# Opening split of the first weight block and first activation rows divided between ScalarE and VectorE, with a shorter TensorE warm-up

A Trainium2 kernel in Tile, reviewed for correctness before it was run.

## The reference

~~~python
import jax, jax.numpy as jnp
from jax import lax
import numpy as np
D_MODEL = 1024
BATCH = 1
SEQ = 256
DEPTH = 2
CHUNK = 64
N_MIXERS = 2
N_CONV_LAYERS = (DEPTH + 1) // 2
N_MLA_LAYERS = DEPTH // 2
D_FF = 2816
FFN_RES_WEIGHT = 0.5
CONV_WIDTH = 31
N_HEADS = 8
QK_NOPE = 128
QK_ROPE = 64
V_HEAD = 128
Q_LORA = 512
KV_LORA = 256
ROPE_THETA = 10000.0
Q_BLOCK = 128
RMS_EPS = 1e-6
POS_OFFSET_MAX = 65536
kernel_name = "hybrid_conformer_conv_mla_macaron"
def rmsnorm(x, g):
    xf = x.astype(jnp.float32)
    y = xf * lax.rsqrt(jnp.mean(xf * xf, axis=-1, keepdims=True) + RMS_EPS) * g.astype(jnp.float32)
    return y.astype(x.dtype)
def swiglu_ffn(h, w1, w3, w2):
    return (jax.nn.silu(h @ w1) * (h @ w3)) @ w2
def conv_module(h, w_pw1, w_dw, g_norm, w_pw2):
    u = h @ w_pw1
    a, b = jnp.split(u, 2, axis=-1)
    u = a * jax.nn.sigmoid(b)
    u = lax.conv_general_dilated(
        u, w_dw[:, None, :].astype(u.dtype), window_strides=(1,),
        padding=[(CONV_WIDTH - 1, 0)],
        dimension_numbers=("NWC", "WIO", "NWC"),
        feature_group_count=D_MODEL)
    u = jax.nn.silu(rmsnorm(u, g_norm))
    return u @ w_pw2
def apply_rope(x, cos, sin):
    half = x.shape[-1] // 2
    xf = x.astype(jnp.float32)
    x1, x2 = xf[..., :half], xf[..., half:]
    out = jnp.concatenate([x1 * cos - x2 * sin, x2 * cos + x1 * sin], axis=-1)
    return out.astype(x.dtype)
def mla(h, positions, w_a, g_q, g_kv, w_uq, w_ukv, w_o):
    a = h @ w_a
    c_q = rmsnorm(a[..., :Q_LORA], g_q)
    c_kv = rmsnorm(a[..., Q_LORA:Q_LORA + KV_LORA], g_kv)
    k_rope = a[..., Q_LORA + KV_LORA:]
    q = jnp.einsum("bsc,chd->bshd", c_q, w_uq)
    q_nope, q_rope = q[..., :QK_NOPE], q[..., QK_NOPE:]
    kv = jnp.einsum("bsc,chd->bshd", c_kv, w_ukv)
    k_nope, v = kv[..., :QK_NOPE], kv[..., QK_NOPE:]
    inv_freq = ROPE_THETA ** (-2.0 * jnp.arange(QK_ROPE // 2, dtype=jnp.float32) / QK_ROPE)
    ang = positions.astype(jnp.float32)[..., None] * inv_freq
    cos, sin = jnp.cos(ang), jnp.sin(ang)
    q_rope = apply_rope(q_rope, cos[:, :, None, :], sin[:, :, None, :])
    k_rope = apply_rope(k_rope, cos, sin)
    seq = h.shape[1]
    scale = (QK_NOPE + QK_ROPE) ** -0.5
    chunk_id = jnp.arange(seq) // CHUNK
    outs = []
    for blk in range(seq // Q_BLOCK):
        q0, q1 = blk * Q_BLOCK, (blk + 1) * Q_BLOCK
        s = (jnp.einsum("bqhd,bkhd->bhqk", q_nope[:, q0:q1], k_nope[:, :q1],
                        preferred_element_type=jnp.float32)
             + jnp.einsum("bqhr,bkr->bhqk", q_rope[:, q0:q1], k_rope[:, :q1],
                          preferred_element_type=jnp.float32)) * scale
        mask = chunk_id[q0:q1, None] >= chunk_id[None, :q1]
        s = jnp.where(mask[None, None], s, -jnp.inf)
        p = jax.nn.softmax(s, axis=-1).astype(v.dtype)
        outs.append(jnp.einsum("bhqk,bkhd->bqhd", p, v[:, :q1]))
    o = jnp.concatenate(outs, axis=1)
    return o.reshape(o.shape[0], seq, N_HEADS * V_HEAD) @ w_o
def setup_inputs(seed: int = 0) -> dict:
    key = jax.random.key(seed)
    ks = jax.random.split(key, 24)
    f32 = jnp.float32
    def w(k, shape, fan_in):
        return jax.random.normal(k, shape, f32) * (fan_in ** -0.5)
    def gain(k, shape):
        return 1.0 + 0.02 * jax.random.normal(k, shape, f32)
    x = jax.random.normal(ks[0], (BATCH, SEQ, D_MODEL), f32)
    offset = jax.random.randint(ks[1], (BATCH, 1), 0, POS_OFFSET_MAX, dtype=jnp.int32)
    positions = offset + jnp.arange(SEQ, dtype=jnp.int32)[None, :]
    return {
        "x": x,
        "positions": positions,
        "ffn_norm1": gain(ks[2], (DEPTH, D_MODEL)),
        "ffn1_w1": w(ks[3], (DEPTH, D_MODEL, D_FF), D_MODEL),
        "ffn1_w3": w(ks[4], (DEPTH, D_MODEL, D_FF), D_MODEL),
        "ffn1_w2": w(ks[5], (DEPTH, D_FF, D_MODEL), D_FF),
        "mix_norm": gain(ks[6], (DEPTH, D_MODEL)),
        "ffn_norm2": gain(ks[7], (DEPTH, D_MODEL)),
        "ffn2_w1": w(ks[8], (DEPTH, D_MODEL, D_FF), D_MODEL),
        "ffn2_w3": w(ks[9], (DEPTH, D_MODEL, D_FF), D_MODEL),
        "ffn2_w2": w(ks[10], (DEPTH, D_FF, D_MODEL), D_FF),
        "conv_w_pw1": w(ks[11], (N_CONV_LAYERS, D_MODEL, 2 * D_MODEL), D_MODEL),
        "conv_w_dw": w(ks[12], (N_CONV_LAYERS, CONV_WIDTH, D_MODEL), CONV_WIDTH),
        "conv_norm": gain(ks[13], (N_CONV_LAYERS, D_MODEL)),
        "conv_w_pw2": w(ks[14], (N_CONV_LAYERS, D_MODEL, D_MODEL), D_MODEL),
        "mla_w_a": w(ks[15], (N_MLA_LAYERS, D_MODEL, Q_LORA + KV_LORA + QK_ROPE), D_MODEL),
        "mla_q_norm": gain(ks[16], (N_MLA_LAYERS, Q_LORA)),
        "mla_kv_norm": gain(ks[17], (N_MLA_LAYERS, KV_LORA)),
        "mla_w_uq": w(ks[18], (N_MLA_LAYERS, Q_LORA, N_HEADS, QK_NOPE + QK_ROPE), Q_LORA),
        "mla_w_ukv": w(ks[19], (N_MLA_LAYERS, KV_LORA, N_HEADS, QK_NOPE + V_HEAD), KV_LORA),
        "mla_w_o": w(ks[20], (N_MLA_LAYERS, N_HEADS * V_HEAD, D_MODEL), N_HEADS * V_HEAD),
        "final_norm": gain(ks[21], (D_MODEL,)),
    }
def reference(x, positions, ffn_norm1, ffn1_w1, ffn1_w3, ffn1_w2, mix_norm, ffn_norm2,
              ffn2_w1, ffn2_w3, ffn2_w2, conv_w_pw1, conv_w_dw, conv_norm, conv_w_pw2,
              mla_w_a, mla_q_norm, mla_kv_norm, mla_w_uq, mla_w_ukv, mla_w_o, final_norm):
    h = x
    for i in range(DEPTH):
        h = h + FFN_RES_WEIGHT * swiglu_ffn(rmsnorm(h, ffn_norm1[i]), ffn1_w1[i], ffn1_w3[i], ffn1_w2[i])
        m = rmsnorm(h, mix_norm[i])
        j = i // N_MIXERS
        if i % N_MIXERS == 0:
            h = h + conv_module(m, conv_w_pw1[j], conv_w_dw[j], conv_norm[j], conv_w_pw2[j])
        else:
            h = h + mla(m, positions, mla_w_a[j], mla_q_norm[j], mla_kv_norm[j],
                        mla_w_uq[j], mla_w_ukv[j], mla_w_o[j])
        h = h + FFN_RES_WEIGHT * swiglu_ffn(rmsnorm(h, ffn_norm2[i]), ffn2_w1[i], ffn2_w3[i], ffn2_w2[i])
    return rmsnorm(h, final_norm)
_drawn_inputs = setup_inputs
def setup_inputs(seed=0):
    import zlib
    import numpy as np
    out = dict(_drawn_inputs(seed))
    spreads = {}
    factors = {'ffn_norm1': 4.755,
     'mix_norm': 4.206,
     'ffn_norm2': 5.764,
     'conv_norm': 3.963,
     'mla_q_norm': 8.0,
     'mla_kv_norm': 8.0,
     'final_norm': 2.762}
    for name, (base, spread) in spreads.items():
        noise = np.random.default_rng([zlib.crc32(name.encode()), seed]).standard_normal(out[name].shape)
        drawn = base * np.exp(spread * noise) if base else spread * noise
        out[name] = __import__('jax').numpy.asarray(drawn.astype(out[name].dtype))
    for name, factor in factors.items():
        out[name] = (out[name] * factor).astype(out[name].dtype)
    return out
~~~

## The kernel before

This version passed the check below.

Parts that the change does not touch are left out, as marked.

~~~python
import math
from contextlib import ExitStack
import numpy as np
import concourse.bass as bass
import concourse.tile as tile
from concourse import mybir
from concourse.masks import make_identity
from concourse._compat import with_exitstack
F32 = mybir.dt.float32
F32R = mybir.dt.float32r
BF16 = mybir.dt.bfloat16
I32 = mybir.dt.int32
AF = mybir.ActivationFunctionType
ALU = mybir.AluOpType
AX = mybir.AxisListType
P = 128
D = 1024
S = 256
NT = S // P
KT = D // P
DFF = 2816
NF = DFF // P
HB = 2048
CHUNK = 64
TAPS = 31
PAD = TAPS - 1
H = 8
NOPE = 128
ROPE = 64
VH = 128
QL = 512
KVL = 256
THETA = 10000.0
EPS = 1e-6
RAW_BUFS = 3
W_BUFS = 4
WARM = 23
PIECES = 2
BEHIND = 6
CONV_DVE = ((0, 0, 31), (2, 0, 31), (4, 0, 31), (5, 0, 31), (7, 0, 13))
CONV_POOL = ((1, 0, 31), (3, 0, 31), (6, 0, 19))
CONV_PE = ((6, 19, 31), (7, 13, 31))
CONV_FIRST = (0, 1)
CONV_LAST = (6, 7)
CONV_ORDER = (0, 2, 1, 4, 3, 5, 6, 7)
CONV_PLAIN = 4
SCALE = float((NOPE + ROPE) ** -0.5)
GCOL = {}
_n = 0
for _name, _w in (("ffn1_0", 8), ("ffn1_1", 8), ("mix_0", 8), ("mix_1", 8), ("ffn2_0", 8),
                  ("ffn2_1", 8), ("conv", 8), ("q", 4), ("kv", 2)):
    GCOL[_name] = _n
    _n += _w
NG = _n
def _parts(x, n, bits):
    out = []
    for _ in range(n):
        e = math.frexp(x)[1] - bits
        p = math.floor(x * 2.0 ** -e) * 2.0 ** e
        out.append(p)
        x -= p
    return out + [x]
@with_exitstack
def trunk(ctx: ExitStack, tc: tile.TileContext, x, xt, pos, invf, gains, gfin, wdw,
          f1w13, f1w2, f2w13, f2w2, cw1, cw2, wa, wuq, wukv, wo, out):
    nc = tc.nc
    const = ctx.enter_context(tc.tile_pool(name="const", bufs=1))
    rawp = ctx.enter_context(tc.tile_pool(name="raw", bufs=RAW_BUFS))
    wp = ctx.enter_context(tc.tile_pool(name="w", bufs=W_BUFS))
    xp = ctx.enter_context(tc.tile_pool(name="x", bufs=1))
    tmp = ctx.enter_context(tc.tile_pool(name="tmp", bufs=2))
    small = ctx.enter_context(tc.tile_pool(name="small", bufs=4))
    dram = ctx.enter_context(tc.tile_pool(name="dram", bufs=1, space=bass.MemoryType.DRAM))
    ps = ctx.enter_context(tc.tile_pool(name="ps", bufs=1, space=bass.MemoryType.PSUM))
    n_uid = [0]
    def uid(s):
        n_uid[0] += 1
        return f"{s}_{n_uid[0]}"
    BANKS = {"A": 4, "B": 3, "C": 1}
    def bank(tag, name):
        return ps.tile([P, 512], F32, tag=tag, name=uid(name), bufs=BANKS[tag])
    blocks = []
    conv_block = {}
    for i in range(2):
        for w13, w2 in ((f1w13, f1w2), (f2w13, f2w2)):
            for cc_ in range(5):
                for m in range(2):
                    blocks += [w13[i, m, 2 * cc_ + a_] for a_ in range(2)]
            blocks += [w13[i, a_, 10] for a_ in range(2)]
            blocks += [w2[i, a_] for a_ in range(NF // 2)]
            if w13 is f1w13:
                if i == 0:
                    for m in (-1, -2, 0, 1, 2, 3, 4, 5, 6, 7, -3, -4):
                        w = cw2[-m - 1] if m < 0 else cw1[m]
                        blocks += [w if -2 <= m < 0 else ("whole", w)]
                        conv_block[m] = len(blocks) - 1
                else:
                    blocks += [wa[0], wa[1], wa[2][:, :1280], wa[3][:, :1280]]
                    blocks += [wuq[2], wuq[0], wukv[0], wukv[1], wuq[1]]
                    blocks += [wo[a_] for a_ in range(H // 2)]
    loaded = []
    n_used = [0]
    ahead_of = {}
    def order(ins, first):
        tc.add_manual_dep(ins.ins, first.name, mybir.DependencyInfo(
            mybir.DependencyClass.NoSync, mybir.DependencyReason.DATA), reason="order")
    def behind(ins):
        for first in ahead_of.get(ins.ins.engine, [])[-BEHIND:]:
            order(ins, first)
    def load(src, pieces=1):
        if isinstance(src, tuple):
            raw = rawp.tile([P, HB], F32, tag="raw", name=uid("raw"))
            nc.sync.dma_start(raw, src[1])
            return raw
        n = src.shape[-1]
        raw = rawp.tile([P, HB], F32, tag="raw", name=uid("raw"))
        hi = wp.tile([P, HB], F32R, tag="hi", name=uid("hi"))
        lo = wp.tile([P, HB], F32R, tag="lo", name=uid("lo"))
        if len(loaded) < 7:
            for i in range(pieces if len(loaded) < 4 else 1):
                c = slice(i * n // pieces, (i + 1) * n // pieces) if len(loaded) < 4 else slice(n)
                fetch(raw[:, c], src[:, c])
        else:
            nc.sync.dma_start(raw[:, :n], src)
        for i in range(pieces):
            c = slice(i * n // pieces, (i + 1) * n // pieces)
            behind(nc.scalar.copy(hi[:, c], raw[:, c]))
            behind(nc.vector.tensor_sub(lo[:, c], raw[:, c], hi[:, c].bitcast(F32)))
        return hi, lo
    def urgent(f):
        def g(*args, **kw):
            traced = nc.cur_bb.bb.instructions
            n = len(traced)
            with tc.high_priority():
                r = f(*args, **kw)
            last = {ins.engine: ins for ins in traced[n:]}
            for engine, ins in last.items():
                ahead_of.setdefault(engine, []).append(ins)
            return r
        return g
    def load_ahead(ahead=W_BUFS - 2):
        load_to(min(len(blocks), n_used[0] + ahead))
    def load_to(last):
        while len(loaded) < last:
            loaded.append(load(blocks[len(loaded)], PIECES))
    def weights(n=1, more=True):
        out = []
        for _ in range(n):
            n_used[0] += 1
            if more:
                load_ahead()
            else:
                load_ahead(0)
            out.append(loaded[n_used[0] - 1])
        return out
    G = const.tile([P, NG], F32, name="G")
    h = [const.tile([P, D], F32, name=f"h{tb}") for tb in range(NT)]
    xk = const.tile([P, KT, S], F32, name="xk")
    nc.scalar.dma_start(xk[:, :1], xt[:, :1])
    nc.scalar.dma_start(G, gains)
    first_raw = [rawp.tile([P, HB], F32, tag="raw", name=uid("raw")) for _ in range(2)]
    first_dma = []
    def fetch(to, src):
        dma = nc.sync.dma_start(to, src)
        if first_dma:
            order(dma, first_dma[-1].ins)
        first_dma.append(dma)
    for k in range(KT):
        c = slice(k % 4 * 512, k % 4 * 512 + 512)
        fetch(first_raw[k // 4][:, c], blocks[k // 4][:, c])
        if k % 2 == 0:
            kx = slice(1, 2) if k == 0 else slice(k, k + 2)
            fetch(xk[:, kx], xt[:, kx])
    ident = const.tile([P, P], F32, name="ident")
    make_identity(nc, ident)
    neghalf = const.tile([P, 1], F32, name="neghalf")
    nc.gpsimd.memset(neghalf, -0.5)
    eps = const.tile([P, 1], F32, name="eps")
    nc.gpsimd.memset(eps, EPS)
    nc.scalar.activation(const.tile([P, 1], F32, name="silu"), neghalf, AF.Silu)
    still = const.tile([P, 256], BF16, name="still")
    nc.vector.memset(still, 0.0)
    def keep_warm(n, tag="C", after=None):
        b = bank(tag, "warm")
        for _ in range(n):
            mm = nc.tensor.matmul(b[:, :256], still[:, :P], still, start=True, stop=True)
            if after is not None:
                order(mm, after.ins)
    keep_warm(WARM)
    def mm3(o, ah, al, bh, bl, start, stop, after=()):
        mm = nc.tensor.matmul(o, ah, bl, start=start, stop=False)
        for a in after:
            order(mm, a.ins)
        nc.tensor.matmul(o, ah, bh, start=False, stop=False)
        return nc.tensor.matmul(o, al, bh, start=False, stop=stop)
    def some(o, kinds, ah, al, bh, bl, start, stop):
        for n, kind in enumerate(kinds):
            mm = nc.tensor.matmul(o, al if kind == "x" else ah, bl if kind == "l" else bh,
                                  start=start and n == 0, stop=stop and n == len(kinds) - 1)
        return mm
    def tbs(tb):
        return slice(tb * P, (tb + 1) * P)
    def rstd(src, n, name, scale_in=1.0, after=()):
        ss = small.tile([P, 2], F32, tag="ss", name=uid("ss"))
        for i in range(2):
            squares(ss, src, n, i, scale_in, after if i else ())
        return power(ss, n, name)
    def squares(ss, src, n, i, scale_in=1.0, after=()):
        nh = n // 2
        junk = tmp.tile([P, 512], F32, tag="s", name=uid("junk"))
        sq = nc.scalar.activation(junk[:, :nh], src[:, i * nh:(i + 1) * nh], AF.Square, scale=scale_in,
                                  accum_out=ss[:, i:i + 1])
        for a in after:
            order(sq, a.ins)
    def power(ss, n, name):
        ms = small.tile([P, 2], F32, tag="ms", name=uid("ms"))
        nc.gpsimd.tensor_tensor(ms[:, 0:1], ss[:, 0:1], ss[:, 1:2], op=ALU.add)
        nc.gpsimd.tensor_scalar(ms[:, 1:2], ms[:, 0:1], 1.0 / n, EPS, op0=ALU.mult, op1=ALU.add)
        r = small.tile([P, 1], F32, tag="r", name=uid(name))
        nc.gpsimd.tensor_tensor(r, ms[:, 1:2], neghalf, op=ALU.pow)
        return r
    def transposed(src, q, n, after=(), turned=None):
        b = bank("B", "tp")
        for j in range(n):
            tp = nc.tensor.transpose(b[:, j * P:(j + 1) * P], src[:, (q + j) * P:(q + j + 1) * P], ident)
            if turned is not None:
                turned.append(tp)
            for a in after:
                order(tp, a.ins)
        return b
    @urgent
    def split_rows(src, q, n, gcol, dh, dl, tb, after=(), low_after=(), turned=None):
        b = transposed(src, q, n, after, turned)
        for j in range(n):
            k = q + j
            g = G[:, gcol + k:gcol + k + 1]
            high = nc.scalar.activation(dh[:, k, tbs(tb)], b[:, j * P:(j + 1) * P], AF.Copy, scale=g)
        for j in range(n):
            k = q + j
            g = G[:, gcol + k:gcol + k + 1]
            low = nc.vector.scalar_tensor_tensor(dl[:, k, tbs(tb)], b[:, j * P:(j + 1) * P], g,
                                                 dh[:, k, tbs(tb)].bitcast(F32), op0=ALU.mult, op1=ALU.subtract)
            for a in low_after:
                order(low, a.ins)
        return high
    class Norm:
        def __init__(self, gname, half=False):
            self.col = GCOL[gname]
            self.half = half
            self.whole = False
            self.xh = xp.tile([P, KT, S], F32R, tag="Xh", name=uid("Xh"))
            self.xl = xp.tile([P, KT, S], F32R, tag="Xl", name=uid("Xl"))
            self.r = [None] * NT
            self.rh = [None] * NT
            self.turned = ()
            self.between = None
        def part(self, tb, q, after=(), low_after=()):
            turned = self.between if tb == 1 else self.turned if q == 0 and self.turned == [] else None
            self.high = split_rows(h[tb], 4 * q, 4, self.col, self.xh, self.xl, tb, after, low_after, turned)
        @urgent
        def rms(self, tb):
            self.r[tb] = rstd(h[tb], D, "R", after=self.turned and (self.first_high,) if tb == 0 else ())
            if self.half:
                r = small.tile([P, 1], F32, tag="rh", name=uid("rh"))
                nc.gpsimd.tensor_scalar(r, self.r[tb], 0.5, None, op0=ALU.mult)
                self.rh[tb] = r
        def early(self, i):
            if i == 1:
                self.part(0, 0)
                self.first_high = self.high
            elif i == 2:
                self.part(0, 1)
                self.rms(0)
            elif i == 3:
                self.part(1, 0)
        def late(self):
            if not self.whole:
                self.part(1, 1)
                self.rms(1)
    @urgent
    def first_rows(X):
        act_last = dve_last = None
        for i in range(2):
            loaded.append((wp.tile([P, HB], F32R, tag="hi", name=uid("hi")),
                           wp.tile([P, HB], F32R, tag="lo", name=uid("lo"))))
        for k in range(KT):
            c = slice(k % 4 * 512, k % 4 * 512 + 512)
            raw = first_raw[k // 4][:, c]
            hi, lo = (w[:, c] for w in loaded[k // 4])
            g = G[:, X.col + k:X.col + k + 1]
            on_act = [nc.vector.tensor_copy(hi, raw) if k == 0 else nc.scalar.copy(hi, raw),
                      nc.scalar.activation(X.xh[:, k, :], xk[:, k, :], AF.Copy, scale=g)]
            on_dve = [nc.vector.tensor_sub(lo, raw, hi.bitcast(F32)),
                      nc.vector.scalar_tensor_tensor(X.xl[:, k, :], xk[:, k, :], g, X.xh[:, k, :].bitcast(F32),
                                                     op0=ALU.mult, op1=ALU.subtract)]
            if k == 0:
                on_dve.insert(0, on_act.pop(0))
            for ins in on_act:
                if act_last is not None:
                    order(ins, act_last.ins)
                act_last = ins
            for ins in on_dve:
                if dve_last is not None:
                    order(ins, dve_last.ins)
                dve_last = ins
    class Plain:
        def __init__(self, gname, act):
            self.col = GCOL[gname]
            self.x = xp.tile([P, KT, S], F32, tag="Xh", name=uid("Xp"))
            self.ss = [small.tile([P, 2], F32, tag="ss", name=uid("ss")) for _ in range(NT)]
            self.turned = []
            self.dg = [xp.tile([P, P], F32, tag=f"dR{tb}", name=uid("dR")) for tb in range(NT)]
        @urgent
        def half(self, tb, i):
            squares(self.ss[tb], h[tb], D, i)
            if tb == 0 and i == 1:
                nc.scalar.activation(small.tile([P, 1], F32, tag="silu", name="sigm"), self.ss[0][:, 1:], AF.Sigmoid)
        @urgent
        def diagonal(self, tb):
            r = power(self.ss[tb], D, "R")
            nc.vector.tensor_scalar(self.dg[tb], ident, r, None, op0=ALU.mult)
        @urgent
        def turn(self, tb, q, after=()):
            b = bank("B", "tp")
            for j in range(4):
                mm = nc.tensor.matmul(b[:, j * P:(j + 1) * P], h[tb][:, (4 * q + j) * P:(4 * q + j + 1) * P],
                                      self.dg[tb], start=True, stop=True)
                for a in after:
                    order(mm, a.ins)
                self.turned.append(mm)
            for j in range(4):
                k = 4 * q + j
                g = G[:, self.col + k:self.col + k + 1]
                if j % 2 == 0:
                    nc.scalar.activation(self.x[:, k, tbs(tb)], b[:, j * P:(j + 1) * P], AF.Copy, scale=g)
                else:
                    nc.vector.tensor_scalar(self.x[:, k, tbs(tb)], b[:, j * P:(j + 1) * P], g, None, op0=ALU.mult)
        def early(self, i):
            self.half(i // 2, i % 2)
            if i % 2 == 1:
                self.diagonal(i // 2)
            if i == 2:
                for q in range(2):
                    self.turn(0, q)
        def late(self, after):
            for q in range(2):
                self.turn(1, q, after)
    class Final:
        def __init__(self, act):
            self.act = act
            self.gf = act.tile([P, D], F32, tag="gf", name="gf")
            nc.sync.dma_start(self.gf, gfin.partition_broadcast(P))
            self.e = [None] * NT
            self.n = [0] * NT
            self.y = {}
        def piece(self, tb, c):
            n = c.stop - c.start
            t = self.act.tile([P, 512], F32, tag="hg", name=uid("hg"), bufs=4)
            q = small.tile([P, 1], F32, tag="fq", name=uid("fq"))
            junk = tmp.tile([P, 512], F32, tag="s", name=uid("junk"))
            nc.scalar.activation(junk[:, :n], h[tb][:, c], AF.Square, scale=D ** -0.5, accum_out=q)
            nc.vector.tensor_mul(t[:, :n], h[tb][:, c], self.gf[:, c])
            self.y.setdefault(tb, []).append((c, t))
            self.n[tb] += n
            if self.n[tb] < D:
                e = small.tile([P, 1], F32, tag="fe", name=uid("fe"))
                nc.gpsimd.tensor_scalar(e, q, EPS if self.e[tb] is None else self.e[tb], None, op0=ALU.add)
                self.e[tb] = e
                return
            r = small.tile([P, 1], F32, tag="r", name=uid("R"))
            m = small.tile([P, 1], F32, tag="ms", name=uid("ms"))
            nc.gpsimd.tensor_tensor(m, q, self.e[tb], op=ALU.add)
            nc.gpsimd.tensor_tensor(r, m, neghalf, op=ALU.pow)
            for i, (c, t) in enumerate(self.y[tb]):
                t = t[:, :c.stop - c.start]
                if i == 0:
                    nc.scalar.activation(t, t, AF.Copy, scale=r)
                else:
                    nc.vector.tensor_scalar(t, t, r, None, op0=ALU.mult)
                (nc.scalar, nc.sync, nc.sync)[i].dma_start(out[tbs(tb), c], t)
    class Rows:
        def __init__(self, zh, zl, nk, last=False):
            self.zh, self.zl, self.nk, self.last = zh, zl, nk, last
            self.o = {(tb, d): bank("A", "o") for tb in range(NT) for d in range(2)}
        def mm(self, part, i, tb, d, o, f0, f1, o0=0, o1=512, after=(), after_last=()):
            hi, lo = part
            for j in range(2):
                f = 2 * i + j
                c = slice(j * D + d * 512 + o0, j * D + d * 512 + o1)
                mm = mm3(o, self.zh[:, f, tbs(tb)], self.zl[:, f, tbs(tb)], hi[:, c], lo[:, c], f == f0,
                         f == f1 - 1, [*after, *after_last] if j else after)
            return mm
        def block(self, i):
            part, = weights()
            for tb in range(NT):
                for d in range(2):
                    apart = self.last and (tb, d) == (1, 1)
                    self.mm(part, i, tb, d, self.o[tb, d], 0, self.nk - (4 if apart else 0))
        def finish(self, rh, make_next, act):
            nb = self.nk // 2
            parts = weights(2)
            def add(tb, c, o):
                if rh is None:
                    nc.vector.tensor_add(h[tb][:, c], o, h[tb][:, c])
                else:
                    nc.vector.scalar_tensor_tensor(h[tb][:, c], o, rh[tb], h[tb][:, c],
                                                   op0=ALU.mult, op1=ALU.add)
            if self.last:
                add(1, slice(512, D), self.o[1, 1])
            nxt = None
            for i, (tb, d) in enumerate((tb, d) for tb in range(NT) for d in range(2)):
                halves = self.last and i == 3
                for o0, o1 in ((0, 256), (256, 512)) if halves else ((0, 512),):
                    o, f0 = (bank("B", "o")[:, :256], self.nk - 4) if halves else (self.o[tb, d], 0)
                    for a, part in enumerate(parts):
                        after = nxt.turned if i == 3 and a == 1 and rh is not None and not self.last else ()
                        after_last = (done, *(nxt.turned if i == 3 else ())) if rh is None and i and a else ()
                        mm = self.mm(part, nb - 2 + a, tb, d, o, f0, self.nk, o0, o1, after, after_last)
                    done = mm
                    c = slice(d * 512 + o0, d * 512 + o1)
                    urgent(add)(tb, c, o)
                    if nxt is None:
                        nxt = make_next(act)
                        if rh is None:
                            nxt.turned = []
                    if self.last:
                        nxt.piece(tb, c)
                    else:
                        nxt.early(i)
            return nxt
    def ffn(X, make_next, beside=lambda: None):
        with tc.tile_pool(name=uid("ffn"), bufs=1) as act:
            return ffn_in(act, X, make_next, beside)
    def ffn_in(act, X, make_next, beside):
        Gh = act.tile([P, NF, S], F32R, tag="Gh", name=uid("Gh"))
        Gl = act.tile([P, NF, S], F32R, tag="Gl", name=uid("Gl"))
        def turn(c, tb, w, g):
            n = w // P
            t = act.tile([P, 512], F32, tag="gt", name=uid("gt"), bufs=2)
            nc.vector.transpose(t[:, :w], g[:, :w].rearrange("p (t j q) -> p j t q", t=n, q=32))
            d = dram.tile([P, w], F32, tag="gd", name=uid("gd"), bufs=4)
            dv = d.rearrange("(j p) (i c) -> i p j c", p=32, c=32 * n)
            for i in range(4):
                nc.sync.dma_start(dv[i], t[32 * i:32 * i + 32, :w].rearrange("p (j c) -> p j c", j=4))
            b = act.tile([P, 512], F32, tag="gb", name=uid("gb"), bufs=3)
            nc.sync.dma_start(b[:, :w], d)
            f = slice(4 * c, 4 * c + n)
            bv = b[:, :w].rearrange("p (i t q) -> p t i q", i=4, q=32)
            gh = Gh[:, f, tbs(tb)].rearrange("p t (i q) -> p t i q", q=32)
            nc.scalar.copy(gh, bv)
            nc.vector.tensor_sub(Gl[:, f, tbs(tb)].rearrange("p t (i q) -> p t i q", q=32), bv, gh.bitcast(F32))
        for c in range(6):
            both = c == 5
            w = 256 if both else 512
            kn = HB // 512
            u = {}
            for m in range(1 if both else 2):
                parts = weights(KT // kn, X.whole or c > 0 or m > 0)
                for tb in range(NT):
                    u[m, tb] = bank("A", "u")
                steps = [(k, tb) for k in range(KT) for tb in range(NT)]
                if not (X.whole and c == 0 and m == 0):
                    steps.sort(key=lambda t: (t[0] // kn, t[1]))
                if not X.whole and c == 0 and m == 0:
                    steps.sort(key=lambda t: t[1])
                if X.whole and c == 0 and m == 0:
                    steps = [(k, tb, kind) for k in range(KT) for kind in "hlx" for tb in range(NT)]
                for i, (k, tb, *kinds) in enumerate(steps):
                    hi, lo = parts[k // kn]
                    j = k % kn
                    after = X.between if X.between and c == 0 and m == 0 and i == 2 else ()
                    args = (X.xh[:, k, tbs(tb)], X.xl[:, k, tbs(tb)], hi[:, j * 512:(j + 1) * 512],
                            lo[:, j * 512:(j + 1) * 512])
                    if kinds:
                        some(u[m, tb], kinds[0], *args, (k, kinds) == (0, ["h"]), (k, kinds) == (KT - 1, ["x"]))
                    else:
                        mm3(u[m, tb], *args, k == 0, k == KT - 1, after)
                    if X.whole and c == 0 and m == 0:
                        if i == 5:
                            load_to(4)
                            for q in range(NT):
                                fetch(h[q], x[tbs(q), :])
# ... lines 483 to 490 left out
            for tb in range(NT):
                s = tmp.tile([P, 512], F32, tag="s", name=uid("s"))
                nc.scalar.activation(s[:, :w], u[0, tb][:, :w], AF.Silu, scale=X.r[tb])
                g = tmp.tile([P, 512], F32, tag="g", name=uid("g"))
# ... lines 495 to 501 left out
    def conv(X, make_next):
        with tc.tile_pool(name="conv", bufs=1) as act:
            return conv_in(act, X, make_next)
    def conv_in(act, X, make_next):
        ones = const.tile([P, P], F32, name="ones")
        nc.gpsimd.memset(ones, 1.0)
        V = act.tile([P, KT, PAD + S], F32, tag="V", name="V")
        nc.gpsimd.memset(V[:, :, :PAD], 0.0)
        Y = act.tile([P, KT, S], F32, tag="Y", name="Y")
# ... lines 511 to 520 left out
        def glu(i, t, gate, u):
            n = t.stop - t.start
            sg = tmp.tile([P, 512], F32, tag="s", name=uid("sg"))
# ... lines 524 to 536 left out
        behind(nc.scalar.activation(small.tile([P, 1], F32, tag="silu", name="silu2"), neghalf, AF.Silu))
# ... lines 538 to 555 left out
        def taps_pool(k, j0, j1, t):
            if j1 - j0 < TAPS and k not in part:
                part[k] = act.tile([P, S], F32, name=uid("part"))
            if k not in odd:
                odd[k] = act.tile([P, S], F32, tag="odd", name=uid("odd"))
            y = [(part[k] if k in part else Y[:, k, :])[:, t], odd[k][:, t]]
            for j in range(j0, j1):
# ... lines 563 to 566 left out
                else:
                    p = act.tile([P, S], F32, tag="prod", name=uid("prod"), bufs=6)
# ... lines 569 to 584 left out
        def square(k, t):
            if k not in sq:
                sq[k] = act.tile([P, S], F32, tag="sq", name=uid("sq"), bufs=4)
# ... lines 588 to 594 left out
        Z = act.tile([P, KT, S], F32, tag="Z", name="Z")
        Zh = act.tile([P, KT - CONV_PLAIN, S], F32R, tag="Zh", name="Zh")
        Zl = act.tile([P, KT - CONV_PLAIN, S], F32R, tag="Zl", name="Zl")
# ... lines 598 to 602 left out
        def normed(tb, after=()):
            ms = small.tile([P, 1], F32, tag="msc", name=uid("msc"))
            nc.scalar.activation(ms, msb[tb][:, :1], AF.Identity, scale=1.0 / D, bias=eps)
            rc = small.tile([P, 1], F32, tag="rc", name=uid("rc"))
# ... lines 607 to 610 left out
            dg = act.tile([P, P], F32, tag="dg", name=uid("dg"), bufs=2)
# ... lines 612 to 616 left out
            for k in rows_order:
                z = act.tile([P, P], F32, tag="z", name=uid("z"), bufs=6)
# ... lines 619 to 668 left out
        def mm(n, tb, d):
# ... lines 670 to 678 left out
            else:
                hi, lo = w
                return mm3(o[tb, d], Zh[:, f, tbs(tb)], Zl[:, f, tbs(tb)], hi[:, c], lo[:, c], start, stop, after)
        @urgent
        def add(tb, d):
# ... lines 684 to 707 left out
    def rope_tables():
        pi = const.tile([P, NT], I32, name="pi")
        fetch(pi, pos)
        fr = const.tile([P, 32], F32, name="fr")
        fetch(fr, invf)
        pf = const.tile([P, NT], F32, name="pf")
        nc.vector.tensor_copy(pf, pi)
        ang = const.tile([P, NT, 32], F32, name="ang")
# ... lines 716 to 720 left out
        k = const.tile(shape, F32, name="turns")
        nc.vector.tensor_scalar(k, a, 1.0 / (2 * math.pi), magic, op0=ALU.mult, op1=ALU.add)
        nc.vector.tensor_scalar(k, k, -magic, None, op0=ALU.add)
        kh = const.tile(shape, F32, name="turns_h")
        nc.vector.tensor_scalar(kh, k, 1.0 / 2048, magic, op0=ALU.mult, op1=ALU.add)
        nc.vector.tensor_scalar(kh, kh, -magic, 2048.0, op0=ALU.add, op1=ALU.mult)
        kl = const.tile(shape, F32, name="turns_l")
        nc.vector.tensor_sub(kl, k, kh)
        r = const.tile(shape, F32, name="red")
# ... lines 730 to 735 left out
        ra = const.tile(shape, F32, name="red_abs")
# ... lines 737 to 739 left out
        cc = const.tile([P, NT, 2, 32], F32, name="cc")
        sn = const.tile([P, NT, 2, 32], F32, name="sn")
# ... lines 742 to 748 left out
    def rope(dst, src, n, cc, sn, tb):
        w = n * 64
        t1 = tmp.tile([P, 512], F32, tag="s", name=uid("rp1"))
        t2 = tmp.tile([P, 512], F32, tag="g", name=uid("rp2"))
# ... lines 753 to 760 left out
    def mla(X, make_next, cc, sn):
        with tc.tile_pool(name="mla", bufs=1) as act:
            return mla_in(act, X, make_next, cc, sn)
    def mla_in(act, X, make_next, cc, sn):
        R = X.r
        CQ = act.tile([P, H, S], F32R, tag="CQ", name="CQ")
        CQh, CQl = CQ[:, :4, :], CQ[:, 4:, :]
        CKh = act.tile([P, 2, S], F32R, tag="CKh", name="CKh")
        CKl = act.tile([P, 2, S], F32R, tag="CKl", name="CKl")
        KR = act.tile([P, 2, S], F32, tag="KR", name="KR")
        nc.gpsimd.memset(KR, 0.0)
        mq = const.tile([P, P], BF16, name="mq")
        nc.gpsimd.memset(mq, 0.0)
        nc.gpsimd.memset(mq[0:1, :CHUNK], 1.0)
        mk = const.tile([P, CHUNK], BF16, name="mk")
        nc.gpsimd.memset(mk, 0.0)
        nc.gpsimd.memset(mk[0:1, :], -1e30)
        def low(parts, w, tb):
            u = bank("A", "a")
            for a in range(2):
                hi, lo = parts[a]
                for j in range(4):
                    k = 4 * a + j
                    mm3(u[:, :w], X.xh[:, k, tbs(tb)], X.xl[:, k, tbs(tb)], hi[:, j * w:(j + 1) * w],
                        lo[:, j * w:(j + 1) * w], k == 0, k == KT - 1)
            return u
        @urgent
        def normed(u, n, tb):
            r2 = rstd(u[:, :n], n, "r2", scale_in=R[tb])
            rr = small.tile([P, 1], F32, tag="rr", name=uid("rr"))
            nc.gpsimd.tensor_tensor(rr, r2, R[tb], op=ALU.mult)
            cn = act.tile([P, n], F32, tag=f"cn{n}", name=uid("cn"), bufs=2)
            nc.vector.tensor_scalar(cn, u[:, :n], rr, None, op0=ALU.mult)
            return cn
        def key_rope(u, tb):
            kx = act.tile([P, 64], F32, tag="kx", name=uid("kx"), bufs=2)
            nc.vector.tensor_scalar(kx, u[:, KVL:KVL + ROPE], R[tb], None, op0=ALU.mult)
            kd = act.tile([P, 2, 64], F32, tag="kd", name=uid("kd"), bufs=2)
# ... lines 799 to 815 left out
        QR = act.tile([P, 4, S], F32, tag="QR", name="QR")
        KN = xp.tile([P, H, S], F32, tag="Xh", name="KN")
        QN = xp.tile([P, H, S], F32, tag="Xl", name="QN")
        VV = act.tile([P, NT, H * VH], F32, tag="VV", name="VV")
        def nope(part, dst, nk, ch, cl, width, h0, heads):
            hi, lo = part
            for i in range(heads[0], heads[1], 2):
                b = bank("A", "nope")
                for e in range(2):
                    for k in range(nk):
                        c = slice(k * width + (i + e) * P, k * width + (i + e + 1) * P)
                        mm3(b[:, e * S:(e + 1) * S], hi[:, c], lo[:, c], ch[:, k, :], cl[:, k, :],
                            k == 0, k == nk - 1)
                nc.scalar.copy(dst[:, h0 + i:h0 + i + 2, :], b.rearrange("p (e t) -> p e t", t=S))
        (hi, lo), = weights()
        qr = []
        for tb in range(NT):
            u = bank("A", "qr")
            for k in range(4):
                mm3(u, CQh[:, k, tbs(tb)], CQl[:, k, tbs(tb)], hi[:, k * 512:(k + 1) * 512],
                    lo[:, k * 512:(k + 1) * 512], k == 0, k == 3)
            if tb == 0:
                for t in range(NT):
                    split_rows(ck[t], 0, 2, GCOL["kv"], CKh, CKl, t)
            q = act.tile([P, 512], F32, tag="cn512", name=uid("qrope"), bufs=2)
# ... lines 841 to 844 left out
        for t in range(NT):
            b = transposed(kd[t], 0, 1)
            for i in range(2):
                half = slice(64 * i, 64 * i + 64)
                nc.scalar.copy(KR[half, i, tbs(t)], b[half, :P])
        for tb in range(NT):
            b = transposed(qr[tb], 0, 4)
            nc.scalar.copy(QR[:, :, tbs(tb)], b.rearrange("p (j t) -> p j t", t=P))
        kpart, = weights()
        nope(kpart, KN, 2, CKh, CKl, D, 0, (0, H))
        (hi, lo), = weights()
        for tb in range(NT):
            for d in range(2):
                b = bank("A", "v")
                for k in range(2):
                    c = slice(k * D + d * 512, k * D + d * 512 + 512)
                    mm3(b, CKh[:, k, tbs(tb)], CKl[:, k, tbs(tb)], hi[:, c], lo[:, c], k == 0, k == 1)
                nc.scalar.copy(VV[:, tb, d * 512:(d + 1) * 512], b)
        Oh = act.tile([P, H, S], F32R, tag="Oh", name="Oh")
        Ol = act.tile([P, H, S], F32R, tag="CQ", name="Ol")
# ... lines 865 to 874 left out
        def softmax(sc):
            nm = small.tile([P, NT], F32, tag="nm", name=uid("nm"))
            sm = small.tile([P, NT], F32, tag="sm", name=uid("sm"))
            pr = act.tile([P, 3 * P], F32, tag="pr", name=uid("pr"), bufs=3)
# ... lines 879 to 889 left out
        def probs(pr):
            b = transposed(pr, 0, 3)
            pt = act.tile([P, 3 * P], F32, tag="ptT", name=uid("ptT"), bufs=2)
            nc.scalar.copy(pt, b[:, :3 * P])
            return pt
        def values(hd, pt):
            b = bank("C", "pv")
            nc.tensor.matmul(b[:, :S], VV[:, 0, hd * VH:(hd + 1) * VH], pt[:, :S], start=True, stop=False)
            nc.tensor.matmul(b[:, P:S], VV[:, 1, hd * VH:(hd + 1) * VH], pt[:, S:], start=False, stop=True)
            nc.scalar.copy(Oh[:, hd, :], b[:, :S])
            nc.vector.tensor_sub(Ol[:, hd, :], b[:, :S], Oh[:, hd, :].bitcast(F32))
        pr, pt = {}, {}
# ... lines 902 to 917 left out
    dw = const.tile([P, KT, TAPS], F32, name="dw")
    diag = {}
    apart = ExitStack()
    dpool = apart.enter_context(tc.tile_pool(name="diag", bufs=1))
    def diagonals():
        fetch(dw, wdw)
        for k, j0, j1 in CONV_PE:
            diag[k] = dpool.tile([P, j1 - j0, P], F32, name=f"diag{k}")
# ... lines 926 to 932 left out
    X = Norm("ffn1_0", half=True)
    first_rows(X)
    X.whole = True
    X = ffn(X, lambda act: Plain("mix_0", act), beside)
    for _ in todo:
        pass
    X = conv(X, lambda act: Norm("ffn2_0", half=True))
    apart.close()
    X = ffn(X, lambda act: Norm("ffn1_1", half=True))
    X = ffn(X, lambda act: Norm("mix_1"))
    cc, sn = rope_tables()
    X = mla(X, lambda act: Norm("ffn2_1", half=True), cc, sn)
# ... lines 945 to 1000 left out
def build(shapes):
    import concourse.bacc as _bacc
    nc = _bacc.Bacc("TRN2", target_bir_lowering=False, num_devices=1)
    args = [nc.dram_tensor(f"in_{n}", s, mybir.dt.from_np(np.dtype(d)), kind="ExternalInput").ap()
            for n, s, d in shapes]
    out = nc.dram_tensor("out", (S, D), F32, kind="ExternalOutput").ap()
# ... lines 1007 to 1016 left out
~~~

## The change

The change shortens the path to the first real matmul. For the first 512-column piece of weights, VectorE rounds the first 256 columns of the high part and ScalarE rounds the rest. ScalarE scales the first activation rows before its half of the copy, so neither engine waits long for the other. With the start expected sooner, the dummy matmuls that keep TensorE warm drop from 23 to 20.

~~~diff
--- before.py
+++ after.py
@@ -33,9 +33,9 @@
 THETA = 10000.0
 EPS = 1e-6
 RAW_BUFS = 3
 W_BUFS = 4
-WARM = 23
+WARM = 20
 PIECES = 2
 BEHIND = 6
 CONV_DVE = ((0, 0, 31), (2, 0, 31), (4, 0, 31), (5, 0, 31), (7, 0, 13))
 CONV_POOL = ((1, 0, 31), (3, 0, 31), (6, 0, 19))
@@ -287,15 +287,17 @@
             c = slice(k % 4 * 512, k % 4 * 512 + 512)
             raw = first_raw[k // 4][:, c]
             hi, lo = (w[:, c] for w in loaded[k // 4])
             g = G[:, X.col + k:X.col + k + 1]
-            on_act = [nc.vector.tensor_copy(hi, raw) if k == 0 else nc.scalar.copy(hi, raw),
+            n = S if k == 0 else 0
+            on_act = [nc.scalar.copy(hi[:, n:], raw[:, n:]),
                       nc.scalar.activation(X.xh[:, k, :], xk[:, k, :], AF.Copy, scale=g)]
             on_dve = [nc.vector.tensor_sub(lo, raw, hi.bitcast(F32)),
                       nc.vector.scalar_tensor_tensor(X.xl[:, k, :], xk[:, k, :], g, X.xh[:, k, :].bitcast(F32),
                                                      op0=ALU.mult, op1=ALU.subtract)]
             if k == 0:
-                on_dve.insert(0, on_act.pop(0))
+                on_act.reverse()
+                on_dve.insert(0, nc.vector.tensor_copy(hi[:, :n], raw[:, :n]))
             for ins in on_act:
                 if act_last is not None:
                     order(ins, act_last.ins)
                 act_last = ins
~~~

## The check

The check is the build for the chip, then a run in the instruction-level simulator with its race detector on. The run must end, and the outputs must be finite and agree with the reference within bounds. The ways it can end:

A. it passes
B. a data race: two accesses to the same memory (SBUF, PSUM or DRAM) that nothing orders, a PSUM bank conflict among them
C. a semaphore race: a wait that different increments can meet, or an increment or clear that is not ordered with a wait and can change what the wait sees
D. deadlock or hang: instructions wait on each other for ever, whether the build finds the cycle, the simulator stops, or the run times out
E. NaN or inf turns up in an output or on the way
F. wrong values: finite, but they differ from the reference by more than the check allows
G. a read of memory that was never written or still holds another tile's data, or an access out of bounds
H. the build refuses the kernel: no space, an operand or instruction that the hardware rules do not allow, or a check of the builder such as low-precision accumulation
I. the chip stops the program with an error

## The review, before the run

**`WARM = 20`.** `keep_warm` issues 20 matmuls instead of 23 into one bank of tag "C". Each has `start=True, stop=True`, and nothing reads the result. Safe.

**Trips k = 1..7 of `first_rows`.** `n` is 0, so `hi[:, n:]` and `raw[:, n:]` are the whole 512-column slices. The lists hold the same instructions in the same order as before. Safe.

**Trip k = 0, coverage and dtypes.** `n = S = 256`. ScalarE writes `hi[:, 256:512]` and VectorE writes `hi[:, 0:256]`. Together they cover the piece with no overlap. Both write float32r from fp32 `raw`, as earlier copies did. The numerics of the split are unchanged.

**Trip k = 0, ScalarE order.** After `on_act.reverse()` the manual edge makes `nc.scalar.copy(hi[:, n:], ...)` follow the `X.xh` activation, although the copy is traced first. The activation reads `xk` and `G` and writes `xh`. The copy reads `raw` and writes `hi`. They share no bytes, so no data edge opposes the manual one. Both first writes go to tiles of different tags, so slot order is not upset. Safe if the scheduler accepts an edge to a later-traced instruction, which a ready-heap scheduler should.

**Trip k = 0, VectorE order: the place that deserves the least trust.** Python creates the instructions in this order:

1. `nc.scalar.copy(hi[:, 256:], raw[:, 256:])`
2. `nc.scalar.activation(X.xh[:, 0, :], ...)`
3. `nc.vector.tensor_sub(lo, raw, hi.bitcast(F32))`
4. `nc.vector.scalar_tensor_tensor(X.xl[:, 0, :], ...)`
5. `nc.vector.tensor_copy(hi[:, :256], raw[:, :256])`, built inside `on_dve.insert(0, ...)`

Inserting at index 0 changes the Python list, not the trace. In the old version the VectorE copy was the first element evaluated in `on_act`, so it was traced before the subtraction. `pop` and `insert` only moved a handle.

Data dependencies follow trace order. Instruction 3 reads `hi[:, 0:512]`. Its only recorded producer is instruction 1, for columns 256..511; no write to columns 0..255 has been traced yet. Instruction 5 then writes columns 0..255, which instruction 3 has read. That is a write-after-read, so 5 must follow 3.

The manual chain says the opposite. `on_dve` is `[tensor_copy, tensor_sub, scalar_tensor_tensor]`, and the loop calls `order(ins, dve_last.ins)`. Its first edge makes the subtraction (3) wait for the copy (5). `order` passes `ins.ins` as the dependent and `first.name` as what it follows, the same direction that `fetch` uses to chain DMAs.

So 3 waits for 5 by the manual edge, and 5 waits for 3 by the recorded overlap. Both are VectorE instructions. NoSync only means no semaphore is emitted; the edge still constrains the schedule. Neither instruction can become ready. The later VectorE pieces are chained behind them, and the first matmuls need `lo` and `hi`. Scheduling should stop during the build.

**Alternatives to the cycle.** If the manual edge were dropped, the subtraction would read 256 columns of `hi` that were never written. The simulator fills those with NaN, giving an unwritten read or NaN. If the write-after-read edge were dropped instead, the manual order would be the intended one and the kernel would pass. Nothing in the code supports dropping either edge: the write-after-read overlap is exact, and other call sites rely on manual edges.

**Other buffers.** `loaded` still gets two `hi`/`lo` pairs before the loop, within `W_BUFS = 4`. `first_raw` still uses two of three `raw` slots. PSUM use and DMA order are untouched, and no explicit semaphore is involved. `urgent` still takes the last traced instruction per engine, which belongs to k = 7.

Chances: A 5%, B 1%, C 1%, D 78%, E 4%, F 1%, G 8%, H 2%, I 0%.

Forecast: D

## The result

The version deadlocked.

~~~text
DeadlockException: Deadlock detected!
Tile raw_16_189 (needed by I-192, InstDMACopy from kernel.py::164) is waiting for a slot of tag 'raw' of pool 'raw' (bufs=3); all of that tag's slots are held by raw_13_180, raw_1_84, raw_2_85.
If the tiles on a line above must be live at the same time, raise bufs= for their tag or give some of them another tag.
  line 1015, in kernel: nc = build([(n, a.shape, a.dtype) for n, a in arrays.items()])
  line 1009, in build: with tile.TileContext(nc, schedule_with_timeline_sim=True) as tc:
~~~

## The repair

A later version passed the same check. Against the failing version:

~~~diff
--- before.py
+++ after.py
@@ -283,26 +283,26 @@
         for i in range(2):
             loaded.append((wp.tile([P, HB], F32R, tag="hi", name=uid("hi")),
                            wp.tile([P, HB], F32R, tag="lo", name=uid("lo"))))
         for k in range(KT):
             c = slice(k % 4 * 512, k % 4 * 512 + 512)
             raw = first_raw[k // 4][:, c]
             hi, lo = (w[:, c] for w in loaded[k // 4])
             g = G[:, X.col + k:X.col + k + 1]
             n = S if k == 0 else 0
+            on_dve = [nc.vector.tensor_copy(hi[:, :n], raw[:, :n])] if n else []
             on_act = [nc.scalar.copy(hi[:, n:], raw[:, n:]),
                       nc.scalar.activation(X.xh[:, k, :], xk[:, k, :], AF.Copy, scale=g)]
-            on_dve = [nc.vector.tensor_sub(lo, raw, hi.bitcast(F32)),
+            on_dve += [nc.vector.tensor_sub(lo, raw, hi.bitcast(F32)),
                       nc.vector.scalar_tensor_tensor(X.xl[:, k, :], xk[:, k, :], g, X.xh[:, k, :].bitcast(F32),
                                                      op0=ALU.mult, op1=ALU.subtract)]
             if k == 0:
                 on_act.reverse()
-                on_dve.insert(0, nc.vector.tensor_copy(hi[:, :n], raw[:, :n]))
             for ins in on_act:
                 if act_last is not None:
                     order(ins, act_last.ins)
                 act_last = ins
             for ins in on_dve:
                 if dve_last is not None:
                     order(ins, dve_last.ins)
                 dve_last = ins
     class Plain:
~~~

## Which parts matter

Each of these was run through the same check:

- only the part of the repair at lines 292 to 294 (from `on_act = [nc.scalar.copy(hi[:, n:], raw[:, n:]),`) of the failing version: deadlocked, as before
- only the part of the repair at lines 299 to 299 (from `on_dve.insert(0, nc.vector.tensor_copy(hi[:, :n], raw[:, :n]))`) of the failing version: read memory that it had not written, or went out of bounds ("RuntimeError: Attempt to read data for sbuf tensor hi_6_138 (id: 20) accessed memory that's partially uninitialized")

## Why

**The fault.** In trip k = 0 of `first_rows` the VectorE copy is created too late. The failing version builds its calls in this order:

1. `nc.scalar.copy(hi[:, n:], raw[:, n:])`, which writes columns 256..511 of the piece.
2. The `nc.scalar.activation` into `X.xh`.
3. `nc.vector.tensor_sub(lo, raw, hi.bitcast(F32))`, which reads columns 0..511.
4. The `scalar_tensor_tensor` into `X.xl`.
5. `nc.vector.tensor_copy(hi[:, :n], raw[:, :n])`, which writes columns 0..255.

The fifth call stands inside `on_dve.insert(0, ...)`. That puts its handle first in a Python list, but the instruction is traced after the subtraction. Data dependencies follow the trace, so the copy must wait until the subtraction has read columns 0..255. The loop over `on_dve` then calls `order(ins, dve_last.ins)`, which makes the subtraction wait for the copy. Neither can be scheduled.

**From the cycle to the message.** Counting `uid` calls, `first_raw` makes raw_1 and raw_2. The warm bank takes 3, `Xh` and `Xl` take 4 and 5, the two `hi`/`lo` pairs take 6 to 9, and `ffn`, `Gh` and `Gl` take 10 to 12. The first `weights(2)` of `ffn_in` then loads raw_13, with hi_14 and lo_15, and after it raw_16.

In code order the holders raw_1, raw_2 and raw_13 come first and fill all three slots. The waiter raw_16 comes last, and its first write is the `nc.sync.dma_start(to, src)` in `fetch`, line 164.

- raw_1 is `first_raw[0]`, and both instructions of the cycle read it.
- raw_2 is `first_raw[1]`. Its subtractions, k = 4 to 7, are chained behind the stuck one.
- raw_13 is read by a VectorE subtraction in `load`. `behind` places that after the last VectorE instruction traced in `first_rows`, the tail of the same chain.

No slot is ever released, so raw_16 waits for ever. The hint about raising `bufs=` does not reach the cause: another slot would leave the cycle in place (not run).

**The repair.** It has two halves, and both are needed. The new line `on_dve = [nc.vector.tensor_copy(hi[:, :n], raw[:, :n])] if n else []`, with `on_dve +=`, traces the copy before the subtraction. Deleting the late `insert` removes the instruction that closes the cycle.

- With the first half alone, an early copy exists but the late one is still traced and inserted in front. The run deadlocked as before.
- With the second half alone, the deadlock was gone. Nothing wrote columns 0..255, and the run stopped on a read of `hi_6_138`, which was "partially uninitialized". By the count above, hi_6 is the first high tile.

This is a cure. On VectorE the trace and the manual chain now agree, and the subtraction has a recorded producer for every column it reads.

**Not involved.** `WARM = 20`, the ScalarE half copy and `on_act.reverse()` all remain in the version that passed. The reversed ScalarE pair shows that a manual edge against trace order can be accepted; those two instructions share no bytes.

**Not settled.** The tool names the slots, not the two opposing edges. The write-after-read edge is inferred from the code and from the two partial runs. Keeping the late copy while dropping the manual edges was not run.

## On a chip

The build stopped, so no program existed to do harm on a chip; this rests on the tool message. The order that the manual chain asks for, copy before subtraction, is the intended one, but order alone would not make it sound on the machine. The Trainium skill, page "VectorE: DVE Perf Modes", reports stale reads when one VectorE instruction reads what the one before it wrote and no semaphore stands between them. The subtraction therefore also needs a wait on the copy, which the recorded read-after-write of the repaired version calls for and a `NoSync` edge alone does not. The traced order has the subtraction read 256 columns of `hi` before anything writes them, which would be a real error; this rests on the code, and neither order was run on a chip.

## The review in hindsight

The review's forecast and its cause were right. The deciding step was to list the calls in the order Python evaluates them and to see that "Inserting at index 0 changes the Python list, not the trace." From there it set the write-after-read over columns 0..255 against the `order` chain and found the two-instruction cycle. It also saw that the old version was safe because its copy was evaluated first, inside `on_act`.

It made one condition explicit, that the reversed ScalarE pair is safe if the scheduler accepts an edge to a later-traced instruction. The passing version keeps that pair, which settles the point.

One small gap: it listed "`first_raw` still uses two of three `raw` slots" as untouched and did not follow the stuck chain into slot release. Those two tiles, and the next one loaded through `behind`, are exactly the holders the tool names. Following the chain would have predicted the message as well as the cause. Its aside that without the write-after-read edge "the kernel would pass" was not run, and it leaves out the wait that the subtraction needs on the copy.

## What to carry to other kernels

When instructions are built inside list expressions and then reordered by `insert`, `pop` or `reverse`, write down the order in which the calls are evaluated, since that is the order from which data dependencies are taken. A manual edge against that order closes a cycle where a recorded dependency already makes the later-traced instruction wait for the earlier one, directly or through other instructions. So for each such edge look for shared bytes that either instruction writes, and for chains through other instructions and slots. Where one instruction reads what the other writes, check too that the write is traced first, since a `NoSync` edge gives an order and not a wait. When a deadlock report names a full tag, ask why the holders' readers never ran before raising `bufs=`. If an instruction is moved to an earlier place, both add the early one and remove the late one: here each half alone still failed.
